# A change to a kernel

A Trainium2 kernel in Tile. Each change is traced through the code before it is run; then its result is given, and at the end why.

## The inputs

From the reference program:

~~~python
D_MODEL = 1024
BATCH = 1
SEQ = 1024
DEPTH = 1
DEC_BATCH = 8
DEC_SEQ = 4
PAST_LEN = 8192
PAGE_SIZE = 128
M_HEADS = 4
M_DK = D_MODEL // 8
M_DV = D_MODEL // 8
M_WIDTH = M_HEADS * M_DV
M_CHUNK = 128
A_HEADS = 8
A_KV_HEADS = 2
A_GROUP = A_HEADS // A_KV_HEADS
A_HEAD_DIM = 64
A_WIDTH = A_HEADS * A_HEAD_DIM
A_KV_WIDTH = A_KV_HEADS * A_HEAD_DIM
WINDOW = 128
ROT_DIM = A_HEAD_DIM // 4
ROPE_THETA = 500000.0
NORM_EPS = 1e-6
IN_SIZES = (M_HEADS * M_DK, M_HEADS * M_DK, M_WIDTH, M_HEADS, M_HEADS, M_WIDTH, M_WIDTH,
            A_WIDTH, A_KV_WIDTH, A_KV_WIDTH, A_WIDTH, D_MODEL, D_MODEL)
IN_COLS = sum(IN_SIZES)
kernel_name = 'hybrid_mlstm_swa_sink_step'
_drawn_inputs = setup_inputs
def setup_inputs(seed: int = 0) -> dict:
    key = jax.random.key(seed)
    ks = jax.random.split(key, 24)
    f32 = jnp.float32
    cw = min(WINDOW, PAST_LEN)
    nrm = lambda k, shape, s: jax.random.normal(k, shape, f32) * s
    b_f = jnp.linspace(3.0, 6.0, M_HEADS, dtype=f32)[None, :] + nrm(ks[17], (DEPTH, M_HEADS), 0.1)
    return {
        'x_prompt': nrm(ks[0], (BATCH, SEQ, D_MODEL), 1.0),
        'x_sample': nrm(ks[1], (DEC_BATCH, DEC_SEQ, D_MODEL), 1.0),
        'state_C': nrm(ks[2], (DEPTH, DEC_BATCH, M_HEADS, M_DK, M_DV), 1.0),
        'state_n': nrm(ks[3], (DEPTH, DEC_BATCH, M_HEADS, M_DK), 1.0),
        'state_m': jax.random.uniform(ks[4], (DEPTH, DEC_BATCH, M_HEADS), f32, 0.0, 2.0),
        'cache_k': nrm(ks[5], (DEPTH, DEC_BATCH, cw, A_KV_HEADS, A_HEAD_DIM), 1.0),
        'cache_v': nrm(ks[6], (DEPTH, DEC_BATCH, cw, A_KV_HEADS, A_HEAD_DIM), 1.0),
        'c_prompt': nrm(ks[7], (BATCH, D_MODEL), 1.0),
        'c_sample': nrm(ks[8], (DEC_BATCH, D_MODEL), 1.0),
        'w_ada': nrm(ks[9], (DEPTH, D_MODEL, 3 * D_MODEL), 0.5 * D_MODEL ** -0.5),
        'b_ada': nrm(ks[10], (DEPTH, 3 * D_MODEL), 0.02),
        'g_norm': 1.0 + nrm(ks[11], (DEPTH, D_MODEL), 0.02),
        'w_in': nrm(ks[12], (DEPTH, D_MODEL, IN_COLS), D_MODEL ** -0.5),
        'b_igate': nrm(ks[13], (DEPTH, M_HEADS), 0.1) - 1.0,
        'b_fgate': b_f,
        'g_mnorm': 1.0 + nrm(ks[14], (DEPTH, M_WIDTH), 0.02),
        'sinks': nrm(ks[15], (DEPTH, A_HEADS), 1.0),
        'w_m_out': nrm(ks[16], (DEPTH, M_WIDTH, D_MODEL), M_WIDTH ** -0.5),
        'w_a_out': nrm(ks[18], (DEPTH, A_WIDTH, D_MODEL), A_WIDTH ** -0.5),
        'w_out': nrm(ks[19], (DEPTH, D_MODEL, D_MODEL), D_MODEL ** -0.5),
        'g_final': 1.0 + nrm(ks[20], (D_MODEL,), 0.02),
    }
def setup_inputs(seed=0):
    import zlib
    import numpy as np
    out = dict(_drawn_inputs(seed))
    spreads = {}
    factors = {}
    for name, (base, spread) in spreads.items():
        noise = np.random.default_rng([zlib.crc32(name.encode()), seed]).standard_normal(out[name].shape)
        drawn = base * np.exp(spread * noise) if base else spread * noise
        out[name] = __import__('jax').numpy.asarray(drawn.astype(out[name].dtype))
    for name, factor in factors.items():
        out[name] = (out[name] * factor).astype(out[name].dtype)
    return out
~~~

## The kernel

This version passes the check below. Parts that the changes do not touch are left out, as marked.

~~~python
from contextlib import ExitStack
import numpy as np
import concourse.bacc as bacc
import concourse.bass as bass
import concourse.tile as tile
from concourse import mybir
from concourse.bass_utils import run_bass_kernel_spmd
F32 = mybir.dt.float32
F32R = mybir.dt.float32r
I32 = mybir.dt.int32
BF16 = mybir.dt.bfloat16
AF = mybir.ActivationFunctionType
# ... lines 13 to 15 left out
DRAM = bass.MemoryType.DRAM
D = 1024
SEQ = 1024
NB = 8
NT = 4
NS = NB * NT
T = SEQ + NS
NH = 4
PAST = 8192
WIN = 128
EPS = 1e-6
NEG = -1e30
KT = D // 128
PIECES = ((0, 384), (384, 384), (768, 288))
# ... lines 30 to 32 left out
def shape_constants():
# ... lines 34 to 66 left out
    sm = np.full((128, 2, WIN + NS), NEG, f)
# ... lines 68 to 72 left out
def job_columns():
    o = np.cumsum([0, 512, 512, 512, 4, 4, 512, 512, 512, 128, 128, 512, 1024])
    mq, mk, mv, mi, mf, mo, mz, aq, ak, av, az, gm, ga = (int(v) for v in o)
# ... lines 76 to 89 left out
class Side:
    def __init__(self, limits):
        self.now = 0.0
        self.streams = {n: {"max": m, "gap": g, "wait": [], "live": [], "next": 0.0} for n, (m, g) in limits.items()}
    def add(self, stream, gen):
        self.streams[stream]["wait"].append(gen)
    def step(self, st, item):
        try:
            item[1] = self.now + next(item[0])
        except StopIteration:
            st["live"].remove(item)
    def tick(self):
        for st in self.streams.values():
            if st["wait"] and len(st["live"]) < st["max"] and self.now >= st["next"]:
                st["live"].append([st["wait"].pop(0), self.now])
                st["next"] = self.now + st["gap"]
            for item in list(st["live"]):
# ... lines 107 to 112 stand in the diff
            while st["wait"] or st["live"]:
                if not st["live"]:
                    st["live"].append([st["wait"].pop(0), self.now])
                item = st["live"][0]
                self.now = max(self.now, item[1])
                self.step(st, item)
def body(tc, a):
    nc = tc.nc
    with ExitStack() as ctx:
        cp = ctx.enter_context(tc.tile_pool(name="cp", bufs=1))
        sp = ctx.enter_context(tc.tile_pool(name="sp", bufs=1))
        ps = ctx.enter_context(tc.tile_pool(name="ps", bufs=1, space=PSUM))
        dp = ctx.enter_context(tc.tile_pool(name="dp", bufs=1, space=DRAM))
        def pg(shape, name):
            return ps.tile(shape, F32, tag="g", bufs=2, name=name)
        def pa(shape, name):
            return ps.tile(shape, F32, tag="a", bufs=2, name=name)
        def pb(shape, name):
            return ps.tile(shape, F32, tag="b", bufs=2, name=name)
        def po(shape, name):
            return ps.tile(shape, F32, tag="o", bufs=2, name=name)
        def zt(shape, name, dt=F32):
            return sp.tile(shape, dt, tag="z", bufs=16, name=name)
        def ht(shape, name, dt=F32):
            return sp.tile(shape, dt, tag="half", bufs=10, name=name)
        def sm(shape, name, bufs=3, dt=F32):
# ... lines 139 to 145 stand in the diff
            if last_pe[0] is not None:
                tc.add_manual_dep(i, last_pe[0].name, mybir.DependencyInfo(
                    mybir.DependencyClass.NoSync, mybir.DependencyReason.DATA), reason="order of the products")
            last_pe[0] = i
        def mm(out, lhsT, rhs, start, stop, share=1, more=False):
            n = int(np.prod(rhs.shape[1:]))
            side.now += max(n, 250) / 2400 if rhs.dtype == F32R else max(n * 4 // share, 128) / 2400
            in_order(nc.tensor.matmul(out, lhsT, rhs, start=start, stop=stop, skip_group_check=more))
        def tr(out, in_, idn):
            side.now += 0.11
            in_order(nc.tensor.transpose(out, in_, idn))
        def recip_sqrt(v, shape, name):
            yi = sm(shape, name + "_y", 2)
            w = sm(shape, name + "_w", 2)
# ... lines 160 to 178 left out
        gmn, bada, gnorm = vec[:, 0:4], vec[:, 4:20], vec[:, 20:28]
        def load_x(p):
            kn = 2 if p < 2 else 3
            ts = []
# ... lines 183 to 192 left out
        S.activation(ct, cT, AF.Tanh, scale=0.5)
        V.scalar_tensor_tensor(ct, ct, 1.0, cT, op0=ALU.add, op1=ALU.mult)
# ... lines 195 to 197 left out
        early = sp.tile([128, 16, 512], F32, tag="hl", bufs=1, name="early")
        def ada_load(chunk, name, home=None):
            raws = []
            for kk in range(KT // 2):
                if home is None:
                    raw = zt([128, 2, 512], f"adar_{name}{kk}")
                else:
                    raw = early[:, home + 2 * kk:home + 2 * kk + 2]
# ... lines 206 to 228 left out
        V.tensor_scalar(gmn, gmn, 0.5, None, op0=ALU.mult)
# ... lines 230 to 254 left out
        def x_rs(ps_, sums):
            blocks = [(p, i, min(128, PIECES[p][1] - i * 128)) for p in ps_ for i in range(3)]
# ... lines 257 to 293 left out
        def granule(name, tag, bufs, dt=F32):
            return sp.tile([128, 4, 128], dt, tag=tag, bufs=bufs, name=name)
        def raw_tile(name):
            return granule(name, "wr", 9)
# ... lines 298 to 303 left out
        def split4(raw, name, eng=V):
            hi, lo = granule(f"wh_{name}", "wh", 4, F32R), granule(f"wl_{name}", "wl", 4, F32R)
            S.copy(hi, raw)
            eng.tensor_tensor(lo, raw, hi.bitcast(F32), op=ALU.subtract)
            return hi, lo
# ... lines 309 to 312 left out
        def piece(w, rh, rl, kn, name, p, evac):
            wh, wl = w
# ... lines 315 to 334 left out
        def prefetch(n, eng=V):
            if n is not None and n not in ready:
                if n not in loaded:
                    preload(n)
                ready[n] = split_weights(*loaded.pop(n), eng)
        order = []
        def job_part(n, p, evac, rh=h_hi, rl=h_lo, kn=KT):
            piece(ready[n], rh, rl, kn, f"{n[0]}{n[1]}", p, evac)
        def job(n, evac, rh=h_hi, rl=h_lo, kn=KT):
            prefetch(n)
            i = order.index(n)
            prefetch(order[i + 1] if i + 1 < len(order) else None)
            for p in range(3):
                job_part(n, p, evac, rh, rl, kn)
            del ready[n]
# ... lines 350 to 365 left out
        def gates(zg, bias):
# ... lines 367 to 395 left out
            bp = pb([128, 128], "bp")
# ... lines 397 to 425 left out
            am, bl = row[:, 0:32], row[:, 32:64]
# ... lines 427 to 502 left out
        at = {}
# ... lines 504 to 536 left out
        def kv_turn():
            kT, kTs, vT, vn, kns, vns = (at.pop(n) if n == "vT" else at[n] for n in ("k", "kTs", "vT", "vn", "kns", "vns"))
            for u in range(2):
# ... lines 540 to 542 left out
                S.copy(vn[:, u * 4:u * 4 + 4], tp)
                yield 6.0
            tp = pb([128, 3, 128], "kvtp")
            tr(tp[:, 0], kT[:, SEQ - 128:SEQ], ident)
            tr(tp[:NS, 1], kTs, ident)
            tr(tp[:NS, 2], vT[:, SEQ:T], ident)
# ... lines 549 to 552 left out
            dma(a["k_p"], kl)
            dma(a["v_p"], vn[:, 7])
            dma(a["k_s"][0:124], a["cache_k"][4:128])
# ... lines 556 to 564 stand in the diff
            p = zt([128, 2, 2, 256], "p")
            mx = sm([128, 4], "mx", 3)
            scs = [pa([128, 2, 256], f"sc{g}_{b0}_{kv}") for kv in range(2)]
            for i, lo in enumerate(los):
                c = (b0 + i) * 128
                qc, kc = slice(c, c + 128), slice(c - 128 + lo, c + 128)
                for kv, r in enumerate(half_rows):
                    mm(scs[kv][:, i, lo:], q[r, qc], kT[r, kc], start=True, stop=True, share=2)
            for kv in range(2):
                for i, lo in enumerate(los):
                    V.tensor_tensor_reduce(p[:, kv, i, lo:], scs[kv][:, i, lo:], amask[:, lo:], 1.0, sink[:, kv, g:g + 1],
                                           ALU.add, ALU.max, accum_out=mx[:, 2 * kv + i:2 * kv + i + 1])
            nmx = sm([128, 8], "nmx", 3)
# ... lines 578 to 594 left out
            pT = zt([128, 2, 4, 128], "pT")
            for kv in range(2):
                pt = pb([128, 4, 128], f"pt{g}_{b0}_{kv}")
                for j in range(n0, 4):
                    tr(pt[:, j], p[:, kv, j // 2, j % 2 * 128:j % 2 * 128 + 128], ident)
                if kv:
                    V.tensor_copy(pT[:, kv, n0:], pt[:, n0:])
                else:
                    S.copy(pT[:, kv, n0:], pt[:, n0:])
            yield 4.0
            oT = po([128, 2, 128], f"oT{g}_{b0}")
            for j in range(n0, 4):
                i, hf = divmod(j, 2)
                for kv in range(2):
# ... lines 609 to 618 stand in the diff
                t = rope(q, c0, n, qT)
                if p == 2:
# ... lines 621 to 635 stand in the diff
            smask = ht([128, 2, WIN + NS], "smask")
            sinkr = cp.tile([128, 1], F32, name="sinkr")
            dma(kc, a["cache_k"])
# ... lines 639 to 641 left out
            yield 6.0
            for u in range(2):
                tq = pb([128, 4, 128], f"kctp{u}")
                for j in range(4):
# ... lines 646 to 652 stand in the diff
                    qb = qpad[:, b].rearrange("p k g t -> p (k g t)")
                    r = slice(32 * w, 32 * w + 32)
                    mm(sc[r, u, 0:WIN], qb, kcT[:, b], start=True, stop=True)
                    mm(sc[r, u, WIN:], qb, kTs, start=True, stop=True)
            p = ht([128, 2, WIN + NS], "ps")
            mx = cp.tile([128, 2], F32, name="mxs")
            for u in range(2):
                V.tensor_tensor_reduce(p[:, u], sc[:, u], smask[:, u], 1.0, sinkr, ALU.add, ALU.max,
# ... lines 661 to 672 left out
            yield 10.0
            pt = pb([128, 4, 128], "pts")
            for u in range(2):
                tr(pt[:, u], p[:, u, 0:WIN], ident)
                tr(pt[:NS, 2 + u], p[:, u, WIN:], ident)
            pT = ht([128, 4, 128], "pTs")
            S.copy(pT[:, 0:2], pt[:, 0:2])
            V.tensor_copy(pT[:NS, 2:4], pt[:NS, 2:4])
            yield 7.0
            o = po([128, NB, 2, 16], "os")
            for b in range(NB):
                u, w = divmod(b, 4)
                ob = o[:, b].rearrange("p k n -> p (k n)")
                mm(ob, vc[:, b], pT[:, u, 32 * w:32 * w + 32], start=True, stop=False)
# ... lines 687 to 698 stand in the diff
        vs = cp.tile([128, NH, NS], F32, name="vs")
        gs = cp.tile([128, NH, NS], F32, name="gs")
        def factors(dot, fl_, ssq, shape, name):
            den = sm(shape, name + "den", 2)
# ... lines 703 to 705 left out
            v = sm(shape, name + "v", 2)
# ... lines 707 to 709 left out
            r = recip_sqrt(v, shape, name + "r")
            V.tensor_tensor(den, den, r, op=ALU.mult)
            return den
        def head_jobs(h):
            q = zt([128, SEQ], f"mq{h}")
            k = zt([128, SEQ], f"mk{h}")
            v = zt([128, SEQ], f"mv{h}")
            def keep(dst, smp, scale, eng):
                def ev(p, acc, c0, n):
                    m = n if p < 2 else 256
                    for o, i in ((dst[:, c0:c0 + m], acc[:, :m]),) + (((smp[:, h], acc[:, 256:288]),) if p == 2 else ()):
                        if eng == "v":
                            V.tensor_copy(o, i)
                        else:
                            S.activation(o, i, AF.Copy, scale=scale)
# ... lines 725 to 750 stand in the diff
            def stage_a(p):
                cs = GROUPS[p]
                m, j0 = len(cs), h * 8 + cs[0]
                c0, w = cs[0] * 128, m * 128
                tk = pb([128, 3, 128], f"tk{h}_{p}")
                for i, c in enumerate(cs):
                    tr(tk[:, i], k[:, c * 128:c * 128 + 128], ident)
                kn = ht([128, 3, 128], "kn")
                S.copy(kn[:, :m], tk[:, :m])
                tv = pb([128, 3, 128], f"tv{h}_{p}")
                for i, c in enumerate(cs):
# ... lines 762 to 766 left out
                for i in range(m):
                    G.tensor_scalar(vw[:, i], vn[:, i], wend[:, j0 + i:j0 + i + 1], None, op0=ALU.mult)
                et = ht([128, 3, 128], "et")
                dma(et[:, :m], st["nmd"][j0:j0 + m].unsqueeze(0).to_broadcast((128, m, 128)))
                G.tensor_tensor(et[:, :m], et[:, :m], cmask.unsqueeze(1).to_broadcast((128, m, 128)), op=ALU.add)
# ... lines 772 to 776 left out
                G.tensor_tensor(qw[:, :m], qw[:, :m], q3, op=ALU.mult)
                w_[p] = kn, vn, vw, et, qw
            def stage_b(p):
# ... lines 780 to 790 stand in the diff
                for i, c in enumerate(cs):
                    Cn = sm([128, 129], "C", 5)
                    if c:
                        V.scalar_tensor_tensor(Cn, chain[-1], dec[:, j0 + i:j0 + i + 1], Un[:, i], op0=ALU.mult, op1=ALU.add)
                    else:
                        V.tensor_copy(Cn, Un[:, i])
                    chain.append(Cn)
                C[0] = chain[-1]
                w_[p] = vn, et, qw, chain
            def stage_c(p):
# ... lines 801 to 803 left out
                num = po([128, 3, 129], f"n{h}_{p}")
# ... lines 805 to 810 left out
                ssq = sm([128, 3], "mssq", 2)
                for i in range(m):
                    jk = sm([128, 128], "mjk", 2, BF16)
# ... lines 814 to 818 left out
            def stage_d(p):
                cs = GROUPS[p]
                m = len(cs)
                c0, w = cs[0] * 128, m * 128
                ns = w_.pop(p)
# ... lines 824 to 841 stand in the diff
            an, sxb, fls, wes = st["an"], st["sxb"], st["fls"], st["wes"]
            kn = ht([96, 128], "skn", F32R)
            z2 = ht([NS, 161], "sz2")
            vn, et = z2[:, 0:129], z2[:, 129:161]
            Cs = zt([128, NB, 129], f"Cs{h}")
            dma(Cs[:, :, 0:128], a["state_C"][h])
            dma(Cs[:, :, 128], a["state_n"][:, h])
            tk = pb([128, 2, 128], f"stk{h}")
            tr(tk[:NS, 0], ks[:, h], ident)
            tr(tk[:NS, 1], vs[:, h], ident)
            S.copy(kn[0:32], tk[:NS, 0])
            S.copy(kn[32:64], tk[:NS, 0])
# ... lines 854 to 860 stand in the diff
            V.tensor_tensor(et, et, S_[:NS], op=ALU.mult)
            qd = ht([128, 8, 36], "qd")
            G.memset(qd, 0.0)
            v3 = lambda t: t.rearrange("p (b t) -> p b t", t=NT)
            V.tensor_tensor(qd[:, :, 0:NT], v3(qs[:, h]), v3(sxb[:, h, 1]), op=ALU.mult)
            qf = qd.rearrange("p b r -> p (b r)")
            wm = sm([NS, NB], "wm", 2)
            V.tensor_scalar(wm, cst[:NS, C_BM:C_BM + NB], wes[:, h:h + 1], None, op0=ALU.mult)
            vf = zt([NS, NB, 129], f"vf{h}")
            V.tensor_tensor(vf, vn.unsqueeze(1).to_broadcast((NS, NB, 129)),
                            wm.unsqueeze(2).to_broadcast((NS, NB, 129)), op=ALU.mult)
            vm = zt([96, NB, 129], f"vm{h}", F32R)
            S.copy(vm[0:32], vf)
            V.tensor_tensor(vm[32:64], vf, vm[0:32].bitcast(F32), op=ALU.subtract)
            V.tensor_copy(vm[64:96], vf)
            yield 9.0
            num = po([128, 129], f"sn{h}")
# ... lines 878 to 881 left out
            ns4 = ht([128, 129], "sns4")
            S.copy(ns4, num)
            G.tensor_tensor(Cs, Cs, sxb[:, h, 2, 0:NB].unsqueeze(2).to_broadcast((128, NB, 129)), op=ALU.mult)
# ... lines 885 to 891 stand in the diff
            dma(a["C_s"][h], Cs[:, :, 0:128])
            dma(a["n_s"][:, h], Cs[:, :, 128])
            tot = po([128, 129], f"st{h}")
            mm(tot[:NS], cst[:, C_S32:C_S32 + NS], ns4, start=True, stop=True)
            ns = ht([NS, 129], "sns")
            S.copy(ns, tot[:NS])
            ssq = sm([NS, 1], "sssq", 2)
            jk = sm([128, 128], "mjk", 2, BF16)
            S.activation(jk[:NS], ns[:, 0:128], AF.Square, accum_out=ssq)
            f = factors(ns[:, 128:129], fls[:, h:h + 1], ssq, [NS, 1], "fs")
            V.tensor_scalar(ns[:, 0:128], ns[:, 0:128], f, None, op0=ALU.mult)
# ... lines 903 to 910 stand in the diff
                dma(raw, src[k][:, c])
                S.copy(his[k][:, c], raw)
                V.tensor_tensor(los[k][:, c], raw, his[k][:, c].bitcast(F32), op=ALU.subtract)
        HALF = slice(0, 512), slice(512, SEQ)
        u = [None] * KT
        taD, tmD = ([dp.tile([128, T], F32, name=f"{n}{d}") for d in range(KT)] for n in ("taD", "tmD"))
        def gated(d, src):
            tt = []
            for p, (c0, n) in enumerate(PIECES):
                tt.append(ht([128, 384], f"tg{d}_{p}"))
                dma(tt[p][:, :n], src[d][:, c0:c0 + n])
# ... lines 922 to 924 left out
        def att_out(d, y):
            u[d] = zt([128, T], f"u{d}")
            tt = gated(d, taD)
            def ev(p, acc, c0, n):
                V.scalar_tensor_tensor(u[d][:, c0:c0 + n], tt[p][:, :n], 1.0, acc[:, :n], op0=ALU.add, op1=ALU.mult)
            job(("w_ao", d), ev, *pick(y), 4)
        def mem_out(d, y):
            tt = gated(d, tmD)
            def ev(p, acc, c0, n):
                t, us = tt[p][:, :n], u[d][:, c0:c0 + n]
# ... lines 935 to 990 stand in the diff
                        t = self.raw[c, kh] = raw_tile(f"wr_{n[0]}{n[1]}_{kh}")
                        dma(t, a["w1"][JOBS[n]][:, 4 * kh:4 * kh + 4])
            def samples(self):
                acc = pb([128, 128], "smp")
                for k in range(4):
                    for j in range(4):
                        mm(acc[32 * j:32 * j + 32], c32[:, 4 * (j % 2) + k], self.raw[j // 2, j % 2][:, k],
                           start=(k == 0), stop=(k == 3), share=4)
                self.sums = ht([128, 128], "smps")
                S.copy(self.sums, acc)
# ... lines 1001 to 1093 stand in the diff
                pass
        steps = lambda g, n: [next(g, None) for _ in range(n)]
        def pair(ks, p, accs):
            c0, n = PIECES[p]
            for k in ks:
                for job_, acc in zip(order[:2], accs):
                    wh, wl = ready[job_]
                    o = acc[:, :n]
                    mm(o, wh(k), h_hi(k, c0, n), start=(k == 0), stop=False)
                    mm(o, wh(k), h_lo(k, c0, n), start=False, stop=False)
                    mm(o, wl(k), h_hi(k, c0, n), start=False, stop=(k == KT - 1))
# ... lines 1105 to 1108 left out
        half = range(4), range(4, KT)
# ... lines 1110 to 1130 left out
        hl = sp.tile([128, KT, T], F32R, tag="hl", bufs=1, name="hl")
        acc = [(pg([128, 384], "g_ak0"), po([128, 384], "g_av0")),
               (po([128, 384], "g_ak1"), pa([128, 384], "g_av1")),
               (pa([128, 384], "g_ak2"), pg([128, 384], "g_av2"))]
# ... lines 1135 to 1166 left out
        for p, (c0, n) in enumerate(PIECES):
# ... lines 1168 to 1173 left out
        def ada_gate():
# ... lines 1175 to 1179 left out
            for j in range(2):
# ... lines 1181 to 1184 left out
                yield from ada_rows(raws, f"ga{j}", mS)
                for dst, n, c in ((gbD, 128, slice(0, 128)), (gsD, NS, slice(128, 160))):
                    gb = ht([128, 512], f"gb{j}")[:n]
                    dma(gb, a["b_gate"][:, cj].to_broadcast((n, 512)))
                    gp = pb([128, 512], f"gp{j}")[:n]
# ... lines 1190 to 1193 left out
                    yield 3.0
            dma(c32, hD[:, :, SEQ:T])
        for h in range(NH):
# ... lines 1197 to 1226 stand in the diff
        ymx = [[ymt[:, x, k] for k in range(4)] for x in range(2)]
        for d in range(KT):
            att_out(d, yax)
            if d % 2:
                split(ymD, *ymx, d // 2)
        wo_h = sp.tile([128, KT, D], F32R, tag="hh", bufs=1, name="wo_h")
        wo_l = []
        for d in range(KT):
            mem_out(d, ymx)
            wo_l.append(zt([128, D], f"wo_l{d}", F32R))
            for i in range(2):
                raw = raw_tile(f"wo{d}_{i}").rearrange("p k n -> p (k n)")
                c = HALF[i]
# ... lines 1240 to 1242 left out
        misc = sp.tile([128, KT, D], F32, tag="hl", bufs=1, name="misc")
# ... lines 1244 to 1257 left out
        def last_norm(tb, xb, n, ss, parts):
# ... lines 1259 to 1265 left out
            lo, hi = slice(0, 512), slice(512, D)
# ... lines 1267 to 1332 left out
    tiles = lambda m, kn: m.reshape(kn, 128, -1, 128).transpose(2, 1, 0, 3)
# ... lines 1334 to 1351 left out
        "w_ao": tiles(np.asarray(i["w_a_out"])[0][arows], 4),
# ... lines 1353 to 1374 left out
def unpack(r):
    kv = lambda t: np.ascontiguousarray(t.transpose(1, 0, 2)).reshape(1, NB, 128, 2, 64)
# ... lines 1377 to 1389 left out
~~~

## The check

Each version is built for the chip and then run in the instruction-level simulator with its race detector on. The run must end, and the outputs must be finite and agree with the reference within bounds. A version can fail by a data race, a semaphore race, a deadlock, NaN or inf, wrong values, a read of memory that it has not written, or a refusal by the build. The simulator fills memory that was never written with NaN and refuses most reads of bytes that still belong to an earlier tile. Tile gives a tile its slot at its first write; tiles of one tag take their slots in the order in which the code first writes them, while other ready work may be reordered; a deadlock over slots is found when the kernel is built. The race detector takes semaphore waits and drains, with what follows from them, as order. Queue order serves between TensorE's matmuls and transposes, except in the row-tile case below; on another engine it does not order a compute instruction's write after an earlier compute instruction's read, whatever the distance. It also counts as data races, when nothing orders them, two engines on one PSUM bank and 32-partition quadrant, reads included; two matmuls from different row tiles of one tiling mode into one bank and quadrant; and two Pool instructions in which different Q7 cores both read or both write the same 16 partitions, the cores being counted from each operand's start partition. A wait on an engine's compute instruction covers its earlier compute instructions. Most reads of SBUF or PSUM bytes last written under another tensor's name are refused, padding included.

## Change 1, to the kernel above

~~~diff
--- before.py
+++ after.py
@@ -107,6 +107,10 @@
                 if self.now >= item[1]:
                     self.step(st, item)
                     break
+    def until(self, done):
+        while not done():
+            self.now += 0.1
+            self.tick()
     def finish(self, *names):
         for n in names:
             st = self.streams[n]
@@ -139,7 +143,7 @@
             return sp.tile(shape, dt, tag=name, bufs=bufs, name=name)
         V, S, G = nc.vector, nc.scalar, nc.gpsimd
         dma = nc.sync.dma_start
-        side = Side({"m": (1, 0.0), "a": (2, 6.0), "x": (1, 0.0), "s": (2, 17.0)})
+        side = Side({"m": (1, 0.0), "a": (2, 6.0), "x": (1, 0.0), "s": (1, 36.0)})
         last_pe = [None]
         def in_order(ins):
             i = getattr(ins, "ins", ins)
@@ -556,9 +560,10 @@
             dma(a["v_s"][0:124], a["cache_v"][4:128])
             dma(a["k_s"][124:128].rearrange("t b e -> b t e"), kns)
             dma(a["v_s"][124:128].rearrange("t b e -> b t e"), vns)
-        ya = [None] * 4
+        oD = [dp.tile([128, SEQ], F32, name=f"oD{g}") for g in range(4)]
+        osm = cp.tile([128, NH, NS], F32, name="osm")
         yaD = [dp.tile([128, T], F32, name=f"yaD{g}") for g in range(4)]
-        def unit(g, q, s, b0):
+        def unit(g, q, b0):
             kT, vn, sink = at["k"], at["vn"], at["sink"]
             los = [128 if b == 0 else 0 for b in (b0, b0 + 1)]
             n0 = 1 if b0 == 0 else 0
@@ -609,10 +614,11 @@
                     r = slice(64 * kv, 64 * kv + 64)
                     mm(oT[r, i], vn[:, b0 + i - 1 + hf, r], pT[:, kv, j], start=(hf == 0 or b0 + i == 0), stop=(hf == 1))
             c0 = b0 * 128
-            V.tensor_tensor(s[:, c0:c0 + 256], oT.rearrange("p c e -> p (c e)"), s[:, c0:c0 + 256], op=ALU.mult)
+            o = ht([128, 256], "ot")
+            V.tensor_copy(o, oT.rearrange("p c e -> p (c e)"))
+            dma(oD[g][:, c0:c0 + 256], o)
         def queries(g):
             qT = zt([128, SEQ], f"q{g}")
-            s = zt([128, T], f"s{g}")
             def ev_q(p, acc, c0, n):
                 q = ht([128, 384], "aq")[:, :n]
                 S.activation(q, acc[:, :n], AF.Copy, scale=0.125)
@@ -621,15 +627,9 @@
                     v3 = lambda x, r: x[r, 256:288].rearrange("p (b t) -> p b t", t=NT)
                     for kv, r in enumerate(half_rows):
                         V.tensor_tensor(at["qpad"][r, :, kv, g], v3(q, r), v3(t, r), op=ALU.add)
-            def ev_z(p, acc, c0, n):
-                t = ht([128, 384], "zt")
-                S.activation(t[:, :n], acc[:, :n], AF.Tanh, scale=0.5)
-                V.scalar_tensor_tensor(s[:, c0:c0 + n], t[:, :n], 1.0, acc[:, :n], op0=ALU.add, op1=ALU.mult)
             job(("aq", g), ev_q)
-            job(("az", g), ev_z)
-            ya[g] = s
             for b0 in (0, 2, 4, 6):
-                side.add("a", unit(g, qT, s, b0))
+                side.add("a", unit(g, qT, b0))
         def sample_attention():
             qpad, vns, kTs = at["qpad"], at["vns"], at["kTs"]
             kc, vc, kcT = (zt([128, 8, 128], n) for n in ("kc", "vc", "kcT"))
@@ -646,7 +646,7 @@
                     tr(tq[:, j], kc[:, u * 4 + j], ident)
                 S.copy(kcT[:, u * 4:u * 4 + 4], tq)
                 yield 3.0
-            sc = pa([128, 2, WIN + NS], "scs")
+            sc = po([128, 2, WIN + NS], "scs")
             for u in range(2):
                 for w in range(4):
                     b = u * 4 + w
@@ -687,12 +687,8 @@
                 mm(ob, vns, pT[:NS, 2 + u, 32 * w:32 * w + 32], start=False, stop=True)
             for kv in range(2):
                 r = slice(64 * kv, 64 * kv + 64)
-                for g in range(4):
-                    ys = ya[g][r, SEQ:T].rearrange("p (b t) -> p b t", t=NT)
-                    V.tensor_tensor(ys, o[r, :, kv, g * NT:(g + 1) * NT], ys, op=ALU.mult)
-            for g in range(4):
-                dma(yaD[g], ya[g])
-                ya[g] = None
+                V.tensor_copy(osm[r].rearrange("p g (b t) -> p b g t", t=NT), o[r, :, kv].rearrange("p b (g t) -> p b g t", t=NT))
+        yhD = [dp.tile([128, SEQ], F32, name=f"yhD{h}") for h in range(NH)]
         ymD = [dp.tile([128, T], F32, name=f"ymD{h}") for h in range(NH)]
         qs = cp.tile([128, NH, NS], F32, name="qs")
         ks = cp.tile([128, NH, NS], F32, name="ks")
@@ -725,26 +721,13 @@
                 return ev
             job(("mq", h), keep(q, qs, float(128 ** -0.5), "s"))
             job(("mk", h), keep(k, ks, 1.0, "s"))
-            job(("mv", h), keep(v, vs, 1.0, "v"))
-            gt = zt([128, T], f"mg{h}")
-            def ev_o(p, acc, c0, n):
-                S.activation(gt[:, c0:c0 + n], acc[:, :n], AF.Tanh, scale=0.5)
-            def ev_z(p, acc, c0, n):
-                t = ht([128, 384], "mzt")
-                S.activation(t[:, :n], acc[:, :n], AF.Tanh, scale=0.5)
-                V.scalar_tensor_tensor(t[:, :n], t[:, :n], 1.0, acc[:, :n], op0=ALU.add, op1=ALU.mult)
-                go = gt[:, c0:c0 + n]
-                V.scalar_tensor_tensor(go, go, 1.0, t[:, :n], op0=ALU.add, op1=ALU.mult)
-                if p == 2:
-                    G.tensor_copy(gs[:, h], gt[:, SEQ:T])
             if h == NH - 1:
                 side.finish("a", "x")
                 side.add("x", sum_blocks())
-            job(("mo", h), ev_o)
-            job(("mz", h), ev_z)
-            side.add("m", head(h, q, k, v, gt))
+            job(("mv", h), keep(v, vs, 1.0, "v"))
+            side.add("m", head(h, q, k, v))
         heads_done = []
-        def head(h, q, k, v, gt):
+        def head(h, q, k, v):
             an, wend, dec, fl = st["an"], st["wend"], st["dec"], st["fl"]
             C = [None]
             w_ = {}
@@ -780,11 +763,11 @@
                 cs = GROUPS[p]
                 m, j0 = len(cs), h * 8 + cs[0]
                 kn, vn, vw, et, qw = w_[p]
-                S_ = pa([128, 3, 128], f"S{h}_{p}")
+                S_ = po([128, 3, 128], f"S{h}_{p}")
                 for i, c in enumerate(cs):
                     mm(S_[:, i], k[:, c * 128:c * 128 + 128], q[:, c * 128:c * 128 + 128], start=True, stop=True)
                 V.tensor_tensor(et[:, :m], et[:, :m], S_[:, :m], op=ALU.mult)
-                Un = pa([128, 3, 129], f"U{h}_{p}")
+                Un = po([128, 3, 129], f"U{h}_{p}")
                 for i in range(m):
                     mm(Un[:, i], kn[:, i], vw[:, i], start=True, stop=True)
                 chain = [C[0]]
@@ -824,18 +807,19 @@
                 ty = pb([128, 3, 128], f"ty{h}_{p}")
                 for i in range(m):
                     tr(ty[:, i], ns[:, i, 0:128], ident)
-                V.scalar_tensor_tensor(gt[:, c0:c0 + w], ty[:, :m].rearrange("p c e -> p (c e)"), gmn[:, h:h + 1],
-                                       gt[:, c0:c0 + w], op0=ALU.mult, op1=ALU.mult)
+                y = ht([128, 384], "yt")[:, :w]
+                S.activation(y, ty[:, :m].rearrange("p c e -> p (c e)"), AF.Copy, scale=gmn[:, h:h + 1])
+                dma(yhD[h][:, c0:c0 + w], y)
             for fn, p, lag in ((stage_a, 0, 6.0), (stage_b, 0, 6.5), (stage_c, 0, 0.5), (stage_a, 1, 9.0),
                                (stage_b, 1, 2.0), (stage_d, 0, 1.0), (stage_c, 1, 2.0), (stage_a, 2, 7.0),
                                (stage_b, 2, 2.5), (stage_d, 1, 3.0), (stage_c, 2, 11.0), (stage_d, 2, 3.0)):
                 fn(p)
                 yield lag
-            dma(ymD[h][:, 0:SEQ], gt[:, 0:SEQ])
             dma(a["C_p"][h], C[0][:, 0:128])
             dma(a["n_p"][:, h:h + 1], C[0][:, 128:129])
             heads_done.append(h)
             if h == NH - 1:
+                side.add("s", sample_attention())
                 for i in range(NH):
                     side.add("s", sample_head(i))
         def sample_head(h):
@@ -854,7 +838,7 @@
             V.tensor_tensor(kn[64:96], tk[:NS, 0], kn[0:32].bitcast(F32), op=ALU.subtract)
             V.tensor_copy(vn[:, 0:128], tk[:NS, 1])
             G.memset(vn[:, 128:129], 1.0)
-            S_ = pa([128, NS], f"sS{h}")
+            S_ = po([128, NS], f"sS{h}")
             mm(S_[:NS], ks[:, h], qs[:, h], start=True, stop=True)
             V.tensor_tensor(et, sxb[:NS, h, 0], cst[:NS, C_CS:C_CS + NS], op=ALU.add)
             S.activation(et, et, AF.Exp, bias=an[:NS, 32 + h:33 + h])
@@ -885,7 +869,7 @@
             yield 0.0
             Cf, vmf = Cs.rearrange("p b e -> p (b e)"), vm.rearrange("p b e -> p (b e)")
             for b0 in range(0, 1032, 344):
-                up = pa([128, 344], f"sU{h}_{b0}")
+                up = pb([128, 344], f"sU{h}_{b0}")
                 mm(up, kn, vmf[:, b0:b0 + 344], start=True, stop=True)
                 V.tensor_tensor(Cf[:, b0:b0 + 344], Cf[:, b0:b0 + 344], up, op=ALU.add)
                 yield 3.0
@@ -903,8 +887,7 @@
             yield 13.0
             ty = pb([128, NS], f"sty{h}")
             tr(ty, ns[:, 0:128], ident[:NS, :NS])
-            V.scalar_tensor_tensor(gs[:, h], ty, gmn[:, h:h + 1], gs[:, h], op0=ALU.mult, op1=ALU.mult)
-            dma(ymD[h][:, SEQ:T], gs[:, h])
+            V.tensor_scalar(gs[:, h], ty, gmn[:, h:h + 1], None, op0=ALU.mult)
         def split(src, his, los, k):
             for c in HALF + (slice(SEQ, T),):
                 raw = ht([128, 512], "yr")[:, :c.stop - c.start]
@@ -935,56 +918,65 @@
                 V.scalar_tensor_tensor(t, t, 1.0, acc[:, :n], op0=ALU.add, op1=ALU.mult)
                 (G if d > 5 else V).tensor_tensor(us, us, t, op=ALU.add)
             job(("w_mo", d), ev, *pick(y), 4)
-        blocks = {}
+        blocks, formed = {}, []
         def block(kh, th):
             return [tuple(x[:, 4 * kh + k, HALF[th]] for x in (hh, hl)) for k in range(4)]
         def block_load(names, k):
             ts = []
             for kh, th in names:
-                ts.append(raw_tile(f"hb{kh}{th}_{k}").rearrange("p k n -> p (k n)"))
+                ts.append(ht([128, 512], f"hb{kh}{th}_{k}"))
                 dma(ts[-1], hD[:, 4 * kh + k, HALF[th]])
             return ts
         def block_split(n, k, t):
             hi, lo = blocks[n][k]
             S.copy(hi, t)
             V.tensor_tensor(lo, t, hi.bitcast(F32), op=ALU.subtract)
+        def block_tiles(n, k):
+            if k % 2 == 0:
+                hi, lo = (zt([128, 2, 512], f"{n}{x}{k}", F32R) for x in "hl")
+                blocks[n] += [(hi[:, j], lo[:, j]) for j in range(2)]
         def sum_blocks():
-            while 2 not in heads_done:
-                yield 1.0
             for n in ("t2", "t3", "t4"):
                 blocks[n] = []
             for k in range(4):
-                t1, t3, t4, t2 = block_load(((0, 0), (0, 1), (1, 0), (1, 1)), k)
-                if k % 2 == 0:
-                    for n in ("t2", "t3", "t4"):
-                        hi, lo = (zt([128, 2, 512], f"{n}{x}{k}", F32R) for x in "hl")
-                        blocks[n] += [(hi[:, j], lo[:, j]) for j in range(2)]
-                yield 4.0
-                G.tensor_tensor(t1, t3, t1, op=ALU.subtract)
-                G.tensor_tensor(t3, t2, t3, op=ALU.subtract)
+                b11, b12, b22 = block_load(((0, 0), (0, 1), (1, 1)), k)
+                block_tiles("t2", k)
+                block_tiles("t3", k)
                 yield 3.0
-                G.tensor_tensor(t2, t2, t1, op=ALU.subtract)
-                block_split("t3", k, t3)
+                G.tensor_tensor(b22, b22, b12, op=ALU.subtract)
+                G.tensor_tensor(b11, b11, b22, op=ALU.add)
                 yield 2.0
-                G.tensor_tensor(t4, t4, t2, op=ALU.subtract)
-                block_split("t2", k, t2)
-                yield 2.0
-                block_split("t4", k, t4)
+                block_split("t3", k, b22)
+                yield 1.0
+                block_split("t2", k, b11)
+            formed.append("t2")
         def sum_block_1():
-            blocks["b11"], blocks["b21"], blocks["b22"] = block(0, 0), block(1, 0), block(1, 1)
-            blocks["t1"] = block(0, 1)
             for k in range(4):
                 t1, t3 = block_load(((0, 0), (0, 1)), k)
-                yield 4.0
+                yield 3.0
                 G.tensor_tensor(t1, t3, t1, op=ALU.subtract)
-                yield 2.5
+                yield 1.5
                 block_split("t1", k, t1)
-        PRODUCTS = ("b11", "t2", "b21", "t3", "t1", "t4", "b22")
+            formed.append("t1")
+        def sum_block_4():
+            while 2 not in heads_done:
+                yield 1.0
+            for k in range(4):
+                b21, = block_load(((1, 0),), k)
+                block_tiles("t4", k)
+                yield 2.0
+                for x in blocks["t2"][k]:
+                    G.tensor_tensor(b21, b21, x.bitcast(F32), op=ALU.subtract)
+                yield 3.0
+                block_split("t4", k, b21)
+            formed.append("t4")
+        OPERANDS = {1: "b11", 2: "b21", 3: "b22", 4: "t4", 5: "t1", 6: "t2", 7: "t3"}
         class Pair:
-            def __init__(self, names):
-                self.names = names
-                self.raw = {}
-                self.w = {}
+            def __init__(self, kind, i):
+                self.kind, self.i = kind, i
+                self.names = kind.names(i)
+                self.name = f"{kind.__name__}{i}"
+                self.raw, self.w, self.held = {}, {}, {}
             def load(self):
                 for c, n in enumerate(self.names):
                     for kh in range(2):
@@ -1001,93 +993,150 @@
             def samples_end(self):
                 o = pb([128, 64], "smpo")
                 mm(o, self.sums, cst[:, C_S64:C_S64 + 64], start=True, stop=True)
-                return o
+                self.kind.samples(self, o.rearrange("p (c s) -> p c s", c=2))
             def first_sums(self):
-                self.s1 = raw_tile("ws1")
-                G.tensor_tensor(self.s1, self.raw[1, 0], self.raw[1, 1], op=ALU.add)
+                self.raw["s1"] = raw_tile("ws1")
+                G.tensor_tensor(self.raw["s1"], self.raw[1, 0], self.raw[1, 1], op=ALU.add)
                 G.tensor_tensor(self.raw[1, 0], self.raw[0, 0], self.raw[1, 0], op=ALU.subtract)
+                G.tensor_tensor(self.raw[0, 0], self.raw["s1"], self.raw[0, 0], op=ALU.subtract)
             def split(self, i):
                 r = self.raw
-                t = (r[0, 0], r[0, 0], r[0, 1], r[1, 0], self.s1, r[1, 1], r[0, 1])[i]
-                self.w[i] = split4(t, f"{self.names[0][0]}{self.names[0][1]}p{i}")
-                if i == 0:
-                    G.tensor_tensor(r[0, 0], self.s1, r[0, 0], op=ALU.subtract)
+                t = {1: r[0, 0], 2: r[0, 1], 3: r[0, 1], 4: r[1, 1], 5: r.get("s1"), 6: r[0, 0], 7: r[1, 0]}[i]
+                self.w[i] = split4(t, f"p{self.name}_{i}_")
                 if i == 2:
                     G.tensor_tensor(r[0, 1], r[0, 1], r[0, 0], op=ALU.subtract)
-        def block_products(pairs, evac, evac_samples, last):
-            jobs = [Pair(n) for n in pairs]
-            def split_ahead(n, i):
-                n, i = (n, i) if i < 7 else (n + 1, i - 7)
-                if n < len(jobs):
-                    jobs[n].split(i)
+            def done(self, c, th, *src):
+                self.kind.evac(self, c, th, *src)
+        def tanh_of(self, src, name):
+            t = ht([128, 512], name)
+            if len(src) == 2:
+                V.tensor_tensor(t, src[0], src[1], op=ALU.add)
+                S.activation(t, t, AF.Tanh, scale=0.5)
+            else:
+                S.activation(t, src[0], AF.Tanh, scale=0.5)
+            return t
+        def silu_of(self, src, name):
+            t = ht([128, 512], name)
+            z = src[0]
+            if len(src) == 2:
+                z = ht([128, 512], name + "z")
+                V.tensor_tensor(z, src[0], src[1], op=ALU.add)
+            S.activation(t, z, AF.Tanh, scale=0.5)
+            V.scalar_tensor_tensor(t, t, 1.0, z, op0=ALU.add, op1=ALU.mult)
+            return t
+        def times(t, src, c, name):
+            o = ht([128, 512], name)
+            dma(o, src[:, c])
+            G.tensor_tensor(t, t, o, op=ALU.mult)
+        class gate:
+            names = lambda d: (("ga", d), ("gm", d))
+            def evac(self, c, th, *src):
+                t = tanh_of(self, src, "gt")
+                dma((taD, tmD)[c][self.i][:, HALF[th]], t)
+            def samples(self, o):
+                t = sm([128, 2, NS], "gts", 2)
+                S.activation(t, o, AF.Tanh, scale=0.5)
+                for c in range(2):
+                    dma((taD, tmD)[c][self.i][:, SEQ:T], t[:, c])
+        class query_gate:
+            names = lambda i: (("az", 2 * i), ("az", 2 * i + 1))
+            def evac(self, c, th, *src):
+                g = 2 * self.i + c
+                t = silu_of(self, src, "zt")
+                times(t, oD[g], HALF[th], "zo")
+                dma(yaD[g][:, HALF[th]], t)
+            def samples(self, o):
+                t = sm([128, 2, NS], "gts", 2)
+                S.activation(t, o, AF.Tanh, scale=0.5)
+                V.scalar_tensor_tensor(t, t, 1.0, o, op0=ALU.add, op1=ALU.mult)
+                for c in range(2):
+                    g = 2 * self.i + c
+                    V.tensor_tensor(t[:, c], t[:, c], osm[:, g], op=ALU.mult)
+                    dma(yaD[g][:, SEQ:T], t[:, c])
+        class head_gate:
+            names = lambda h: (("mo", h), ("mz", h))
+            def evac(self, c, th, *src):
+                self.held[c, th] = (silu_of if c else tanh_of)(self, src, f"hg{c}")
+                if (1 - c, th) in self.held:
+                    g, z = self.held.pop((0, th)), self.held.pop((1, th))
+                    V.scalar_tensor_tensor(z, g, 1.0, z, op0=ALU.add, op1=ALU.mult)
+                    times(z, yhD[self.i], HALF[th], "hy")
+                    dma(ymD[self.i][:, HALF[th]], z)
+            def samples(self, o):
+                h = self.i
+                t = sm([128, 2, NS], "gts", 2)
+                S.activation(t, o, AF.Tanh, scale=0.5)
+                V.scalar_tensor_tensor(t[:, 1], t[:, 1], 1.0, o[:, 1], op0=ALU.add, op1=ALU.mult)
+                V.scalar_tensor_tensor(t[:, 0], t[:, 0], 1.0, t[:, 1], op0=ALU.add, op1=ALU.mult)
+                V.tensor_tensor(t[:, 0], t[:, 0], gs[:, h], op=ALU.mult)
+                dma(ymD[h][:, SEQ:T], t[:, 0])
+        def block_products(jobs, hook):
+            flat = [(0, 1)]
+            for n in range(len(jobs)):
+                flat += [(n, i) for i in ((5, 6, 2, 7) if n else (6, 2, 7, 5))]
+                if n + 1 < len(jobs):
+                    flat.append((n + 1, 1))
+                flat += [(n, 3), (n, 4)]
+            def split_ahead(j):
+                if j < len(flat):
+                    jobs[flat[j][0]].split(flat[j][1])
+            bank = lambda pool, name: pool([128, 512], name)
             jobs[0].load()
             yield
             jobs[0].samples()
+            split_ahead(0)
             jobs[0].first_sums()
-            jobs[0].split(0)
-            jobs[0].split(1)
+            split_ahead(1)
             yield
-            for n, job_ in enumerate(jobs):
+            X, W, Y, Z, NX = None, None, None, None, None
+            for j, (n, i) in enumerate(flat):
+                job_ = jobs[n]
                 nxt = jobs[n + 1] if n + 1 < len(jobs) else None
-                bank = {}
-                for i, bn in enumerate(PRODUCTS):
-                    if i == 0 and nxt:
-                        nxt.load()
-                    if i == 4 and nxt:
+                hook(n, i)
+                if i == 6 and nxt:
+                    nxt.load()
+                split_ahead(j + 2)
+                if i == 1:
+                    o = NX = bank(pg, "bx")
+                elif i == 5:
+                    o = Z = bank(pa, "bz")
+                else:
+                    o = {2: X, 3: W, 4: Y, 6: W, 7: Y}[i]
+                new = i in (1, 5)
+                wh, wl = job_.w.pop(i)
+                for k in range(4):
+                    bh, bl = blocks[OPERANDS[i]][k]
+                    mm(o, wh[:, k], bh, start=(new and k == 0), stop=False, more=not new)
+                    mm(o, wh[:, k], bl, start=False, stop=False, more=not new)
+                    mm(o, wl[:, k], bh, start=False, stop=(k == 3), more=not new)
+                    if k < 3:
+                        side.tick()
+                if i == 6:
+                    Y = bank(pa, "by")
+                    S.copy(Y, W)
+                    job_.samples_end()
+                elif i == 2:
+                    job_.done(0, 0, X)
+                    if nxt:
+                        nxt.samples()
                         nxt.first_sums()
-                    if nxt is None:
-                        last(i)
-                    split_ahead(n, i + 2)
-                    key = (0, 1, 0, 2, 3, 2, 3)[i]
-                    new = key not in bank
-                    if new:
-                        bank[key] = (pg if key % 2 == 0 else pa)([128, 512], f"bp{i}")
-                    o = bank[key]
-                    wh, wl = job_.w.pop(i)
-                    for k in range(4):
-                        bh, bl = blocks[bn][k]
-                        mm(o, wh[:, k], bh, start=(new and k == 0), stop=False, more=not new)
-                        mm(o, wh[:, k], bl, start=False, stop=False, more=not new)
-                        mm(o, wl[:, k], bh, start=False, stop=(k == 3), more=not new)
-                        if k < 3:
-                            side.tick()
-                    if i == 0:
-                        p1 = ht([128, 512], "p1")
-                        S.copy(p1, o)
-                        evac_samples(n, job_.samples_end())
-                    elif i == 1:
-                        u2 = p1
-                        V.tensor_tensor(u2, p1, o, op=ALU.add)
-                    elif i == 2:
-                        evac(n, 0, 0, None, o)
-                        if nxt:
-                            nxt.samples()
-                    elif i == 3:
-                        u3 = ht([128, 512], "u3")
-                        V.tensor_tensor(u3, u2, o, op=ALU.add)
-                    elif i == 4:
-                        evac(n, 1, 1, u3, o)
-                    elif i == 5:
-                        evac(n, 1, 0, u2, o)
-                    else:
-                        evac(n, 0, 1, u2, o)
-                    side.tick()
-        def gate_evac(d, c, th, base, o):
-            t = ht([128, 512], f"gt{d}") if c == th == 0 or c > th else base
-            if base is None:
-                S.activation(t, o, AF.Tanh, scale=0.5)
-            else:
-                V.tensor_tensor(t, base, o, op=ALU.add)
-                S.activation(t, t, AF.Tanh, scale=0.5)
-            dma((taD, tmD)[c][d][:, HALF[th]], t)
-        def gate_samples(d, o):
-            t = sm([128, 2, NS], "gts", 2)
-            S.activation(t, o.rearrange("p (c s) -> p c s", c=2), AF.Tanh, scale=0.5)
-            for c in range(2):
-                dma((taD, tmD)[c][d][:, SEQ:T], t[:, c])
+                elif i == 5:
+                    p5 = ht([128, 512], "p5")
+                    S.copy(p5, Z)
+                elif i == 3:
+                    job_.done(0, 1, p5, W)
+                elif i == 4:
+                    job_.done(1, 0, Y)
+                if i == (7 if n else 5):
+                    job_.done(1, 1, p5, Y)
+                if i == 3 or j == 0:
+                    X = NX
+                    W = bank(pg, "bw")
+                    S.copy(W, X)
+                side.tick()
         order += [("ak", 0), ("av", 0)]
         for h in range(NH):
-            order += [(n, h) for n in ("aq", "az", "mq", "mk", "mv", "mo", "mz")]
+            order += [(n, h) for n in ("aq", "mq", "mk", "mv")]
         order += [None] + [(n, d) for n in ("w_ao", "w_mo") for d in range(KT)]
         def run(gen):
             for _ in gen:
@@ -1197,30 +1246,33 @@
             if h == 1:
                 side.add("x", ada_gate())
             queries(h)
-            if h == NH - 1:
-                side.add("a", sample_attention())
             head_jobs(h)
+        blocks["b11"], blocks["b21"], blocks["b22"] = block(0, 0), block(1, 0), block(1, 1)
+        blocks["t1"] = block(0, 1)
         side.add("x", sum_block_1())
+        side.add("s", sum_block_4())
         yax, ymx = [[], []], []
-        uses = {}
-        def last_pair(i):
-            if i == 2:
+        pairs = [Pair(gate, d) for d in range(KT)] + [Pair(query_gate, i) for i in range(2)] + [Pair(head_gate, h) for h in range(NH)]
+        def hook(n, i):
+            if n == 0 and i in (6, 5, 4):
+                side.until(lambda: {6: "t2", 5: "t1", 4: "t4"}[i] in formed)
+            if n == len(pairs) - NH and i == 1:
                 side.finish("m", "s")
-                for k in range(2):
-                    for x in range(2):
-                        yax[x].append(zt([128, T], f"ya{x}{k}", F32R))
-                    split(yaD, *yax, k)
-            if i == 4:
-                for k in range(2, 4):
-                    for x in range(2):
-                        yax[x].append(zt([128, T], f"ya{x}{k}", F32R))
-                    split(yaD, *yax, k)
-                prefetch(("w_ao", 0))
-        gates = block_products([(("ga", d), ("gm", d)) for d in range(KT)], gate_evac, gate_samples, last_pair)
-        next(gates)
-        next(gates)
-        side.finish("x")
-        for _ in gates:
+            if n == len(pairs) - 1:
+                if i == 5:
+                    load_ya(0, 2)
+                if i == 7:
+                    load_ya(2, 4)
+                    prefetch(("w_ao", 0))
+        def load_ya(k0, k1):
+            for k in range(k0, k1):
+                for x in range(2):
+                    yax[x].append(zt([128, T], f"ya{x}{k}", F32R))
+                split(yaD, *yax, k)
+        work = block_products(pairs, hook)
+        next(work)
+        next(work)
+        for _ in work:
             pass
         banks[:] = [pg, pg, pa, pa]
         ymt = sp.tile([128, 2, 4, T], F32R, tag="hl", bufs=1, name="ymt")
~~~

### Trace

1. Hunks, in order.
 - `Side.until`: ticks `now` until a predicate holds.
 - Stream `s`: limits go from (2, 17.0) to (1, 36.0).
 - `unit`: `oT` is copied to an `ht` tile and sent to DRAM `oD[g]`. `queries` loses `s` and the `az` job.
 - `sample_attention`: `scs` moves from tag a to tag o, and the result goes to `osm`.
 - `head_jobs`/`head`: the `mo`/`mz` jobs and `gt` go. `S_`/`Un` move to tag o, and the output goes through `yt` to `yhD`.
 - `sample_head`: `sS` to tag o, `sU` to tag b, and `gs` is now plainly written.
 - `sum_blocks`, `sum_block_1`, `sum_block_4`: t2/t3, t1 and t4 formed separately.
 - `Pair`, the gate classes and `block_products`: a new order `flat`, and PSUM banks X, W (tag g), Y, Z (tag a), of which W and Y are seeded by `S.copy`.
 - Main loop: 14 pairs, with `hook` and `load_ya`.

2. `until` and streams. At (0,6), (0,5) and (0,4) the loop waits for t2, t1 and t4. The x stream runs `sum_blocks` and then `sum_block_1`. The s stream runs `sum_block_4`, which needs `2 not in heads_done` to clear; `until` keeps ticking stream m, so head 2 ends. Every predicate becomes true while code is generated, so no endless loop is found.

3. Attention output. `oD[g]` gets columns `c0:c0+256` for b0 = 0, 2, 4, 6, which is all 1024. `side.finish("a", "x")` at h = 3 emits the last of them before any query gate reads them. `osm` is written for both 64-partition halves with (b, g, t) views of equal shape. It is read by `query_gate.samples` from pair 8 on, about 150 us of modelled matmul time after the pairs start; `sample_attention` is queued when head 3 ends, roughly 50 us in. The order is a matter of schedule but has wide room. `gs` and `yhD` are first read at pair 10, after `side.finish("m", "s")`.

4. zt slots, 16. After the head loop: t2 and t3 hold 8, head 3 holds 3, t4 takes 4, giving 15. Later kc/vc/kcT or Cs/vf/vm replace the head's 3. `load_ya(0, 2)` takes 4 beside 12, giving 16. `load_ya(2, 4)` comes at (13,7), after product 6 has read t2 for the last time, which returns 4. No cycle here.

5. wr slots, 9. A pair holds 4 raw tiles plus `s1`, and `nxt.load()` at i == 6 adds 4, giving 9. `nxt.first_sums()` needs a tenth. For n = 0 it runs after j = 2, where `split_ahead(4)` has already made split 5, the last read of `s1`. A slot is coming free, so no deadlock.

6. Algebra. With A11 = raw[0,0], A12 = raw[0,1], A21 = raw[1,0], A22 = raw[1,1]: S1 = A21+A22, S3 = A11-A21, S2 = S1-A11, S4 = A12-S2. t3 = b22-b12, t2 = b11+t3, t1 = b12-b11, t4 = b21-t2. X = P1+P2. W = P1+P6, then +P3, with P5 added by `done(0, 1, p5, W)`. Y = P1+P6+P7, with P5 for (1,1), and +P4 for (1,0). These are the four right blocks, provided each split reads the operand its index names.

7. Does split 1 always see A11? `first_sums` ends with `G.tensor_tensor(self.raw[0, 0], self.raw["s1"], self.raw[0, 0], op=ALU.subtract)`, after which raw[0,0] holds S2. Split 1 and split 6 both take `r[0, 0]`, so split 1 must be coded before `first_sums` and split 6 after it.
 - Pair 0: `split_ahead(0)` is (0,1), then `jobs[0].first_sums()`, then `split_ahead(1)` is (0,6). Right.
 - `flat` by hand: 0:(0,1), 1:(0,6), 2:(0,2), 3:(0,7), 4:(0,5), 5:(1,1), 6:(0,3), 7:(0,4), 8:(1,5), 9:(1,6), 10:(1,2), 11:(1,7), 12:(2,1).
 - Pair 2: at j = 10, `split_ahead(12)` makes split (2,1) ahead of the product, and `nxt.first_sums()` for pair 2 follows it under `elif i == 2`. Right, and the pattern repeats with period 7 up to pair 13.
 - Pair 1: at j = 2 the call is `split_ahead(4)`, which is (0,5). After that product, `nxt.first_sums()` runs for pair 1. Only at j = 3 does `split_ahead(5)` make split (1,1).
 So split 1 of pair 1 reads `r[0, 0]` after it became S2. Tile's dependency tracking follows code order, so it makes the split wait for the overwrite: no race, just the wrong operand. P1 of pair 1 is (A21+A22-A11)·b11 instead of A11·b11.

8. How far it travels. NX, then X and the copy W, then Y, all carry that P1, so all four blocks of `ga1`/`gm1` for the 1024 prompt tokens are wrong by (A21+A22-2·A11)·b11, an error of the same size as the value. `tanh_of` keeps it finite, and `taD[1]`, `tmD[1]` gate `u[1]`, which feeds the output product. Samples are not touched, since `nxt.samples()` precedes `first_sums`.

9. Seeded banks. `S.copy(W, X)` writes PSUM from ScalarE and the products then use `start=False`. The Trainium skill's PSUM page says ScalarE writes neither set nor clear the written bits, that a matmul without the first flag overwrites where the bit is clear, and that a first-flag matmul clears the whole 2 KiB bank on its quadrants. From pair 1 on, W and Y reuse banks whose 512 columns pair 0's products have set. For pair 0 the earlier tenants decide. The last printed tag-a users before pair 0 are the `sc` tiles, where each `mm(scs[kv][:, i, lo:], ..., start=True)` clears the bank, so after i = 1 only columns 256:512 stay set; Y's first product would then overwrite the seed in columns 0:256. Tag g held job pieces of at most 384 columns, which would leave 384:512 clear in W. The exact last tenants lie in omitted lines, but the direction is again lost sums, finite and silent.

10. Remaining places. wh/wl: splits run two ahead, so at most 3 of 4 slots are live until the last pair, where `prefetch(("w_ao", 0))` takes the fourth. Tag g: bx of pair n+1 takes the bank freed by `done(0, 0, X)`, and bw takes the bank freed by `done(0, 1, p5, W)`. At the last pair `NX` is the old bx, still a valid tile, and the copy is never read. Tag a: bz returns after the p5 copy, by after `done(1, 0, Y)`. Operands: Pool ops touch SBUF only; `S.activation(..., scale=gmn[:, h:h + 1])` is a legal per-partition scale; DMA sources are SBUF or DRAM. `head_gate.held` keeps three tiles at most before two of them combine, well under the 10 of `half`. Nothing there stops the build or the run.

11. Weighing. The fault of step 7 is certain on every schedule, because it sits in the order of the code itself. Step 9 points the same way for pair 0 and rests partly on omitted lines. No build refusal, deadlock or race was found ahead of them. The forecast is a run that ends with finite outputs that disagree with the reference on the prompt tokens.

Verdict before the run: it gives wrong values (chance of passing: 4 in 100).

### Result

The version passed the check.

## Why change 1 passed

A near version deadlocked:

~~~text
DeadlockException: Deadlock detected!
Tile vm0_5022 (needed by I-5023, InstTensorCopy from kernel.py::857) is waiting for a slot of tag 'z' of pool 'sp' (bufs=15); all of that tag's slots are held by Cs0_4999, t2h0_4055, t2h2_4250, t2l0_4056, t2l2_4251, t3h0_4057, t3h2_4252, t3l0_4058, t3l2_4253, t4h0_4234, t4h2_4298, t4l0_4235, t4l2_4299, vc_4833, vf0_5020.
Tile wm_5698 (needed by I-5699, InstTensorScalarPtr from kernel.py::852) is waiting for a slot of tag 'wm' (without tag= or offset=, a tile's tag is its name) of pool 'sp' (bufs=2); all of that tag's slots are held by wm_5218, wm_5474.
[cut]
~~~

From that version to this one:

~~~diff
--- before.py
+++ after.py
@@ -137,12 +137,12 @@
             return ps.tile(shape, F32, tag="o", bufs=2, name=name)
         def zt(shape, name, dt=F32):
-            return sp.tile(shape, dt, tag="z", bufs=15, name=name)
+            return sp.tile(shape, dt, tag="z", bufs=16, name=name)
         def ht(shape, name, dt=F32):
-            return sp.tile(shape, dt, tag="half", bufs=12, name=name)
+            return sp.tile(shape, dt, tag="half", bufs=10, name=name)
         def sm(shape, name, bufs=3, dt=F32):
             return sp.tile(shape, dt, tag=name, bufs=bufs, name=name)
         V, S, G = nc.vector, nc.scalar, nc.gpsimd
         dma = nc.sync.dma_start
-        side = Side({"m": (1, 0.0), "a": (2, 6.0), "x": (1, 0.0), "s": (2, 17.0)})
+        side = Side({"m": (1, 0.0), "a": (2, 6.0), "x": (1, 0.0), "s": (1, 36.0)})
         last_pe = [None]
         def in_order(ins):
~~~

The easiest break was tag `z`. Blocks t2, t3 and t4 hold 4 tiles each, 12 in all, until the last products. Sample work needs three more: `kc`, `vc`, `kcT` in the attention, or `Cs`, `vf`, `vm` in a head.

The near version allowed two `s` generators 17 apart and 15 slots. Its message lists those 12 tiles plus `vc_4833`, `Cs0_4999` and `vf0_5020`, so `vm0_5022` found no slot. Head 0 had started while the attention still held `vc`. Likely its last reads, `mm(ob, vc[:, b], ...)`, stood behind head 0 in the `in_order` product chain. The `wm` entry is likely a consequence.

Here `"s": (1, 36.0)` lets a head start only after the attention generator has ended, with every `vc` read already coded: 12 + 3 = 15 of `bufs=16`. The sixteenth slot serves `load_ya(0, 2)`, 12 + 4. By count it would also have taken `vm0_5022`; whether one of the changed limits would do alone was not run. `load_ya(2, 4)` follows the last pair's product 6, the last use of t2.

In the kernel before the change, `sample_attention` ran in stream `a`, and `side.finish("a", "x")` emptied it before `sum_blocks`. The slot rule comes from the check's description and the message.

On a chip. No chip run of this version is shown, and a pass in the simulator leaves that open.

The trace in hindsight. Step 11's forecast went wrong; step 8's local account of the error stands. Step 7's order recounts correctly: `flat[5]` is (1,1), split at j = 3, after `nxt.first_sums()` at j = 2, so the passing version has it. That an error "of the same size as the value" must exceed the bounds was assumed.

The error touches one of eight gate blocks, prompt tokens only. `w_ada` is drawn at `0.5 * D_MODEL ** -0.5`. If, as is likely, the omitted tail adds the gated branch to x, the output moves little. Pair 1's outputs were not compared separately (not run).

Step 9's lines also stand here. Lost seeds in pair 0 are unproved: the last tenants are not printed, and the pass shows only that no excess reached the outputs.

Step 4 counted slots rightly but never named `(1, 36.0)` as what keeps `vc` and a head's three tiles apart. Step 3's "wide room" for `osm` rests on modelled time in both pairs that read it, 8 and 9; `side.finish("m", "s")` comes only at (10,1), after those reads.

To carry over. When tiles held to the end of a long product chain share a tag with side work, count the slots for every pair of generators the stream limit lets overlap. Before forecasting wrong values from a local operand error, estimate how much of it reaches a checked output.
